# Layered trunk: two gated FFNs around a hybrid token mixer

A Trainium2 kernel in raw Bass, and a series of changes to it. Each change is traced through the code, then its result is given.

Each pass of the layer loop runs a gated FFN, a token mixer with recurrent, sliding-window and further attention branches, and a second FFN, each on a normalised copy of the residual `x_sb`. The sync engine loads weights into three `raw` slots; the scalar engine copies each slot into a rounded high part, and the vector engine subtracts to form the low part. The tensor engine builds its products with these weights from three matmuls of such parts, and works in eight PSUM banks. The pool engine writes the constants, finishes each norm's `rstd` and does part of the mixer. Each engine runs its own loop over `DEPTH`, and only semaphores order them: a `Signal` turns a layer and an index into a wait value, and a `Chain` makes an engine wait for its own previous instruction.

## The inputs

The reference program's inputs, by name, type and shape:

~~~text
x: float32 [1, 256, 1024]
ffn1_norm: float32 [2, 1024]
ffn1_w_in: float32 [2, 1024, 5632]
ffn1_w_out: float32 [2, 2816, 1024]
mix_norm: float32 [2, 1024]
mix_w_in: float32 [2, 1024, 2592]
mix_w_out: float32 [2, 1024, 1024]
rw_mu: float32 [2, 1056]
rw_w0: float32 [2, 256]
rw_w_up: float32 [2, 64, 256]
rw_a0: float32 [2, 256]
rw_a_up: float32 [2, 64, 256]
rw_g_up: float32 [2, 160, 256]
rw_k_k: float32 [2, 256]
rw_k_a: float32 [2, 256]
rw_r_k: float32 [2, 4, 64]
rw_gn_g: float32 [2, 256]
rw_gn_b: float32 [2, 256]
sw_sinks: float32 [2, 8]
ffn2_norm: float32 [2, 1024]
ffn2_w_in: float32 [2, 1024, 5632]
ffn2_w_out: float32 [2, 2816, 1024]
final_norm: float32 [1024]
~~~

## The kernel

This version passes the check below. Parts that the changes do not touch are left out, as marked.

~~~python
from contextlib import ExitStack
import concourse.bass as bass
from concourse import mybir
ALU = mybir.AluOpType
ACT = mybir.ActivationFunctionType
AX_X = mybir.AxisListType.X
F32 = mybir.dt.float32
F32R = mybir.dt.float32r
BF16 = mybir.dt.bfloat16
P = 128
BANK = 512
NORM_EPS = 1e-6
GN_EPS = 64e-5
WINDOW = 128
HD = 64
FAR = 1e30
def hybrid_trunk(
    nc, x, ffn1_norm, ffn1_w_in, ffn1_w_out, mix_norm, mix_w_in, mix_w_out, rw_mu, rw_w0, rw_w_up,
    rw_a0, rw_a_up, rw_g_up, rw_k_k, rw_k_a, rw_r_k, rw_gn_g, rw_gn_b, sw_sinks, ffn2_norm,
    ffn2_w_in, ffn2_w_out, final_norm, out,
):
    _, T, D = x.shape
    DEPTH, F, _ = ffn1_w_out.shape
    TT = T // P
    KT = D // P
    GW = 2 * P
    NG = F // GW
    C = rw_w0.shape[1]
    CT = C // P
    NH = C // HD
    SB = NH * HD
    LORA = rw_w_up.shape[1]
    GATE = rw_g_up.shape[1]
    GH = GATE // 2
    SWH = sw_sinks.shape[1]
    SWKV = 2
    GRP = SWH // SWKV
    SCALE = HD ** -0.5
    E05 = 0.6065306597126334
    assert T == 2 * P and F % GW == 0 and CT == 2 and NH == 4 and LORA == 64
    RW0 = 3 * SB
    SW0 = RW0 + 3 * C + 2 * LORA + GATE
    IN_COLS = [
# ... lines 44 to 51 left out
    NIN = len(IN_COLS)
    OUT_KT = [0, 4, 6, 2]
    NMIX = NIN + len(OUT_KT)
    SLOTS = 3
    MIX_USES = [len(range(s, NMIX, SLOTS)) for s in range(SLOTS)]
    USES = [2 * NG + m for m in MIX_USES]
    PIECE = [KT * max(n for _, n in IN_COLS[s::SLOTS]) for s in range(SLOTS)]
    NORMS = 3
    ctx = ExitStack()
    with ctx:
        def sb(name, shape, dt=F32):
            return ctx.enter_context(nc.sbuf_tensor(name, shape, dt))
        class Signal:
            def __init__(self, name, per_layer, before=0, step=1):
                self.sem = ctx.enter_context(nc.semaphore(name))
                self.per_layer, self.before, self.step = per_layer, before, step
            def __call__(self, layer, n):
                return self.sem, (layer * self.per_layer + (n + self.before)) * self.step
        class Chain(Signal):
            def __init__(self, name, per_layer):
                super().__init__(name, per_layer)
                self.n = 0
            def link(self, eng, layer, instruction):
                self.n += 1
                instruction.then_inc(self.sem, 1)
                eng.wait_ge(*self(layer, self.n))
            def ended(self):
                assert self.n == self.per_layer, (self.n, self.per_layer)
        x_sb = sb("x_sb", [P, TT, D])
        xs = sb("xs", [P, TT, D])
        gain = sb("gain", [P, D])
        ssq = sb("ssq", [P, TT])
        meansq = sb("meansq", [P, TT])
        rstd = sb("rstd", [P, TT])
        eps = sb("eps", [P, 8])
        gn_eps = sb("gn_eps", [P, 8])
        minus_half = sb("minus_half", [P, 8])
        act_hi = sb("act_hi", [P, KT, T], F32R)
        act_lo = sb("act_lo", [P, KT, T], F32R)
        raw = [sb(f"raw{s}", [P, PIECE[s]]) for s in range(SLOTS)]
# ... lines 92 to 96 left out
        hid_lo = sb("hid_lo", [P, 2, T], F32R)
        ident = sb("ident", [P, P])
        ones = sb("ones", [P, P])
        suffix = sb("suffix", [P, P])
        head_ones = sb("head_ones", [P, P])
        head_of = sb("head_of", [P, 2])
        before = sb("before", [P, 3 * P], BF16)
        not_before = sb("not_before", [P, 3 * P], BF16)
        pair_mask = sb("pair_mask", [P, 2, 2, P], BF16)
        LEVELS = [2 ** i for i in range(7)]
# ... lines 107 to 129 left out
        NZ = 2
# ... lines 131 to 181 left out
        bonus_v = view(xs_flat, 2 * NZ * W3, TT, C)
        swk = view(krk, NZ * W3, 2, T)
        swv = view(krk, NZ * W3 + 2 * T, TT, SWKV * HD)
        sw_max3 = sb("sw_max3", [P, SWH, 3])
        sw_max = sb("sw_max", [P, 2, SWH])
        sw_neg = sb("sw_neg", [P, 2, SWH])
        sw_es = sb("sw_es", [P, 2, SWH])
        sw_den = sb("sw_den", [P, 2, SWH])
        bank = [ctx.enter_context(nc.psum_tensor(f"bank{i}", [P, BANK], F32)) for i in range(8)]
        GATE_B, UP_B, Y_B = bank[0], bank[1], bank[2:6]
        TR_B = [bank[6], bank[7], bank[0], bank[1]]
        consts = ctx.enter_context(nc.semaphore("consts"))
        consts_ready = ctx.enter_context(nc.semaphore("consts_ready"))
        slots_free = ctx.enter_context(nc.semaphore("slots_free"))
        x_loaded = ctx.enter_context(nc.semaphore("x_loaded"))
        stored = ctx.enter_context(nc.semaphore("stored"))
        loaded = [Signal(f"loaded{s}", USES[s], step=16) for s in range(SLOTS)]
        hi_ready = [Signal(f"hi_ready{s}", USES[s]) for s in range(SLOTS)]
        split_ready = [Signal(f"split_ready{s}", USES[s], before=1) for s in range(SLOTS)]
        used = [Signal(f"used{s}", USES[s], before=1) for s in range(SLOTS)]
        NPAR = 14
        gain_loaded = Signal("gain_loaded", NORMS, step=16)
        params = Signal("params", NPAR, step=16)
        params_pool = Signal("params_ready", 2)
        x_ready = Signal("x_ready", NORMS * TT, before=TT)
        ssq_ready = Signal("ssq_ready", NORMS * TT)
        rstd_ready = Signal("rstd_ready", NORMS * TT)
        xs_ready = Signal("xs_ready", NORMS * TT, before=1)
        xt_ready = Signal("xt_ready", NORMS * 4)
# ... lines 211 to 216 left out
        y_ready = Signal("y_ready", NORMS)
        pool_chain = Chain("pool_chain", 8)
        act_chain = Chain("act_chain", 5)
        dve_chain = Chain("dve_chain", 41)
# ... lines 221 to 281 left out
        TILE_PAIRS = 3
# ... lines 283 to 286 left out
        rwt_split = Signal("rwt_split", TT)
        def mix_use(m):
            return m % SLOTS, NG + m // SLOTS
        def ffn_use(ffn, slot, i):
            return (0 if ffn == 0 else NG + MIX_USES[slot]) + i
        def block3(t, n, width):
            return t[:, 0:n * width].rearrange("p (k c) -> p k c", k=n)
        def wide(t):
            return t[:].rearrange("p a b -> p (a b)")
        block = ctx.enter_context(nc.Block())
        @block.sync
        def _(sp):
            sp.dma_start(x_sb[:], x.rearrange("b (t p) d -> p (b t) d", p=P)).then_inc(x_loaded, 16)
            def gain_load(layer, norm, w):
                sp.wait_ge(slots_free, 1)
                sp.wait_ge(*xs_ready(layer, norm * TT))
                sp.dma_start(gain[:], w.to_broadcast([P, D])).then_inc(gain_loaded.sem, 16)
            def row(w, layer):
                return w[bass.ds(layer, 1), :]
            def load(layer, slot, use, dst, src):
                sp.wait_ge(slots_free, 1)
                sp.wait_ge(*split_ready[slot](layer, use))
                sp.dma_start(dst, src).then_inc(loaded[slot].sem, 16)
            def load_in(layer, ffn, w, slot, i):
                src = w.rearrange("l (k p) c -> l p k c", p=P)
                col = slot * F + i * GW
                load(layer, slot, ffn_use(ffn, slot, i), block3(raw[slot], KT, GW),
                     src[layer, :, :, bass.ds(col, GW)])
            def load_down(layer, ffn, w, i):
                src = w.rearrange("l (g k p) c -> l p g k c", k=2, p=P)
                load(layer, 2, ffn_use(ffn, 2, i), block3(raw[2], 2, D), src[layer, :, i, :, :])
            def ffn_loads(layer, ffn, w_in, w_out):
                load_in(layer, ffn, w_in, 0, 0)
                load_in(layer, ffn, w_in, 1, 0)
                load_down(layer, ffn, w_out, 0)
                load_in(layer, ffn, w_in, 0, 1)
                load_in(layer, ffn, w_in, 1, 1)
                with sp.Fori(1, NG - 1) as i:
                    load_down(layer, ffn, w_out, i)
                    load_in(layer, ffn, w_in, 0, i + 1)
                    load_in(layer, ffn, w_in, 1, i + 1)
                load_down(layer, ffn, w_out, NG - 1)
            def param_loads(layer):
                def par(dst, src):
                    sp.dma_start(dst, src).then_inc(params.sem, 16)
                rkv = slice(0, 3 * C)
                wa = slice(3 * C, 3 * C + 2 * LORA)
                with nc.allow_non_contiguous_dma(reason="parameters of a few hundred bytes"):
                    par(p_mu[:, 0:6], rw_mu[bass.ds(layer, 1), rkv].rearrange("a (c p) -> p (a c)", p=P))
                    par(p_mu[:, 6:7], rw_mu[bass.ds(layer, 1), wa].rearrange("a p -> p a"))
                    par(p_mug[:], rw_mu[bass.ds(layer, 1), 3 * C + 2 * LORA:]
                        .rearrange("a (c p) -> p (a c)", p=GH))
                    for n, w in enumerate((rw_w0, rw_a0, rw_k_k, rw_k_a)):
                        par(p_vec[:, n, :], row(w, layer).rearrange("a (c p) -> p (a c)", p=P))
                    par(p_vec[:, 4, :], rw_r_k[bass.ds(layer, 1), :, :]
                        .rearrange("a (c h) d -> (h d) (a c)", c=CT))
                par(wa_up[0:LORA, :], rw_w_up[layer, :, :])
                par(wa_up[LORA:P, :], rw_a_up[layer, :, :])
                par(g_up[:], rw_g_up.rearrange("l (j p) c -> l p j c", p=GH)[layer, :, :, :])
                par(gn[:, 0, :], row(rw_gn_g, layer).to_broadcast([P, C]))
                par(gn[:, 1, :], row(rw_gn_b, layer).to_broadcast([P, C]))
                par(sinks[:], row(sw_sinks, layer).to_broadcast([P, SWH]))
            def mixer_loads(layer):
                w_in = mix_w_in.rearrange("l (k p) c -> l p k c", p=P)
                w_out = mix_w_out.rearrange("l (k p) c -> l p k c", p=P)
                for m in range(NMIX):
                    slot, use = mix_use(m)
                    if m < NIN:
                        c0, n = IN_COLS[m]
                        load(layer, slot, use, block3(raw[slot], KT, n), w_in[layer, :, :, c0:c0 + n])
                    else:
                        kt = OUT_KT[m - NIN]
                        load(layer, slot, use, block3(raw[slot], 2, D), w_out[layer, :, kt:kt + 2, :])
            with sp.Fori(0, DEPTH) as layer:
                gain_load(layer, 0, row(ffn1_norm, layer))
                ffn_loads(layer, 0, ffn1_w_in, ffn1_w_out)
# ... lines 363 to 366 left out
                ffn_loads(layer, 1, ffn2_w_in, ffn2_w_out)
            gain_load(DEPTH, 0, final_norm.rearrange("(a d) -> a d", a=1))
            sp.wait_ge(*xs_ready(DEPTH, TT))
            sp.dma_start(out.rearrange("b (t p) d -> p (b t) d", p=P), xs[:]).then_inc(stored, 16)
            sp.wait_ge(stored, 16)
        @block.gpsimd
        def _(pool):
            n_const = [0]
            def const(instruction):
                n_const[0] += 1
                instruction.then_inc(consts, 1)
                pool.wait_ge(consts, n_const[0])
            def keep(t, pattern, base, channel, fill=0.0):
                const(pool.affine_select(t, t, pattern, ALU.is_ge, fill, base, channel))
            const(pool.memset(ones[:], 1.0))
            for t in (ident, suffix, head_ones):
                const(pool.tensor_copy(t[:], ones[:]))
            keep(ident[:], [[1, P]], 0, -1)
            keep(ident[:], [[-1, P]], 0, 1)
            keep(suffix[:], [[-1, P]], 0, 1)
            keep(head_ones[:], [[-HD, 2], [0, HD]], 0, 1)
            keep(head_ones[:], [[HD, 2], [0, HD]], HD - 1, -1)
            const(pool.tensor_copy(head_of[:], head_ones[:].rearrange("p (h d) -> p h d", h=2)[:, :, 0]))
            const(pool.memset(before[:], 1.0))
            const(pool.memset(not_before[:], 0.0))
            for lo in (0, 2 * P):
                keep(before[:, lo:lo + P], [[1, P]], -1, -1)
                keep(not_before[:, lo:lo + P], [[1, P]], -1, -1, -FAR)
            const(pool.memset(pair_mask[:], 1.0))
            keep(pair_mask[:, :, 0, :], [[0, 2], [1, P]], -1, -1)
            keep(pair_mask[:, :, 1, :], [[0, 2], [1, P]], 0, -1)
            const(pool.memset(level_mask[:], 0.0))
            const(pool.memset(level0_t[:], 0.0))
            for i, n in enumerate(LEVELS):
                first = level_mask[:, i, :].rearrange("p (b r u) -> p b r u", r=2, u=n)[:, :, 0, :]
                const(pool.memset(first, 1.0))
                keep(first, [[-2 * n, P // (2 * n)], [0, n]], -n, 1)
                keep(first, [[2 * n, P // (2 * n)], [0, n]], 2 * n - 1, -1)
            second = level0_t[:].rearrange("p (b r) -> p b r", r=2)[:, :, 1]
            const(pool.memset(second, 1.0))
            keep(second, [[-2, P // 2]], 0, 1)
            keep(second, [[2, P // 2]], 0, -1)
            const(pool.iota(dist[:, 0:P], [[-1, P]], 0, 1, allow_small_or_imprecise_dtypes=True))
            const(pool.iota(dist[:, P:], [[-1, 2 * P]], P, 1, allow_small_or_imprecise_dtypes=True))
            keep(dist[:, 0:P], [[-1, P]], 0, 1, FAR)
            keep(dist[:, P:], [[-1, 2 * P]], P, 1, FAR)
            keep(dist[:, P:], [[1, 2 * P]], WINDOW - 1 - P, -1, FAR)
            const(pool.memset(s0[:], 0.0))
            const(pool.memset(eps[:], NORM_EPS))
            const(pool.memset(gn_eps[:], GN_EPS))
            pool.memset(minus_half[:], -0.5).then_inc(consts_ready, 1)
            pool.wait_ge(consts_ready, 1)
            def norm_rstd(layer, norm):
                for t in range(TT):
                    pool.wait_ge(*ssq_ready(layer, norm * TT + t + 1))
                    ms = meansq[:, t:t + 1]
                    ins = pool.tensor_tensor(ms, ssq[:, t:t + 1], eps[:, 0:1], ALU.add)
                    yield ins
                    pool.tensor_tensor(rstd[:, t:t + 1], ms, minus_half[:, 0:1], ALU.pow) \
                        .then_inc(rstd_ready.sem, 1)
            def rstd_of(layer, norm):
                for ins in norm_rstd(layer, norm):
                    pool_chain.link(pool, layer, ins)
            def mixer(layer):
                for n, t in enumerate((lora_p[:, 0:1], gate_p[:, :, 0:1], k_p[:, :, 0:1], r_p[:, :, 0:1],
                                       v_p[:, :, 0:1], cum[:, :, 0:1])):
                    pool.memset(t, 0.0).then_inc(zeroed.sem, 1)
                pool.wait_ge(*zeroed(layer, 6))
                def diff(m, d, src):
                    pool.tensor_tensor(d, src[..., 0:T], src[..., 1:T + 1], ALU.subtract) \
                        .then_inc(shifted.sem, 1)
                pool.wait_ge(*proj_out(layer, 1))
                diff(0, xwa, lora_p)
                pool.wait_ge(*gate_out(layer, 1))
                diff(0, xg, gate_p)
                for m, d, src in ((1, kx, k_p), (2, rx, r_p), (3, vx, v_p)):
                    pool.wait_ge(*proj_out(layer, m + 1))
                    diff(m, d[:], src)
                for h in range(NH):
                    pool.wait_ge(*sbz_read(layer, h + 1))
                    if h >= NZ:
                        pool.wait_ge(*arg_ready(layer, h + 1 - NZ))
                    pool.tensor_tensor(z_m[:, h % NZ, :], z_s[:, h % NZ, :], not_before[:], ALU.add) \
                        .then_inc(sbm_ready.sem, 1)
                pool.wait_ge(*bonus_ready(layer, 1))
                pool.wait_ge(*v_ready(layer, 1))
                pool.tensor_tensor(
                    bonus_v[:].rearrange("p q (h d) -> p (q h) d", h=NH),
                    v_tok[:].rearrange("p q (h d) -> p (q h) d", h=NH),
                    bonus[:].rearrange("p q h -> p (q h)").unsqueeze(2).to_broadcast([P, TT * NH, HD]),
                    ALU.mult).then_inc(bonus_v_ready.sem, 1)
                for q in range(TT):
                    pool.wait_ge(*y_var(layer, q + 1))
                    pool_chain.link(pool, layer, pool.tensor_tensor(
                        y_rstd[:, q, :], y_rstd[:, q, :], gn_eps[:, 0:NH], ALU.add))
                    pool.tensor_tensor(y_rstd[:, q, :], y_rstd[:, q, :], minus_half[:, 0:NH], ALU.pow) \
                        .then_inc(y_rstd_ready.sem, 1)
            with pool.Fori(0, DEPTH) as layer:
                rstd_of(layer, 0)
                rstd_of(layer, 1)
                mixer(layer)
                rstd_of(layer, 2)
            pool_chain.ended()
            pool_chain.n = 0
            rstd_of(DEPTH, 0)
        @block.scalar
        def _(act):
            def hi(layer, slot, use, n):
                act.wait_ge(*loaded[slot](layer, use + 1))
                act.wait_ge(*used[slot](layer, use))
                act.copy(w_hi[slot][:, 0:n], raw[slot][:, 0:n]).then_inc(hi_ready[slot].sem, 1)
            def ffn_hi(layer, ffn, slot, i):
                hi(layer, slot, ffn_use(ffn, slot, i), KT * GW)
            def mix_hi(layer, m):
                slot, use = mix_use(m)
                hi(layer, slot, use, KT * IN_COLS[m][1] if m < NIN else 2 * D)
            def norm_squares(layer, norm):
                for t in range(TT):
                    act.wait_ge(*x_ready(layer, (norm - 1) * TT + t + 1))
                    act.activation(xs[:, t, :], x_sb[:, t, :], ACT.Square, scale=D ** -0.5,
                                   accum_out=ssq[:, t:t + 1]).then_inc(ssq_ready.sem, 1)
            def norm_hi(layer, norm):
                for b in range(4):
                    t, k0 = b // 2, 4 * (b % 2)
                    act.wait_ge(*xt_ready(layer, norm * 4 + b + 1))
                    act.copy(act_hi[:, k0:k0 + 4, t * P:(t + 1) * P],
                             TR_B[b][:].rearrange("p (k t) -> p k t", k=4)).then_inc(act_hi_ready.sem, 1)
            def ffn(layer, ffn):
                def gate(i):
                    n = ffn * NG + i
                    act.wait_ge(*used[0](layer, ffn_use(ffn, 0, i) + 1))
                    if not isinstance(i, int) or i > 0:
                        act.wait_ge(*hid_ready(layer, n))
                    act.activation(silu[:], GATE_B[:], ACT.Silu).then_inc(silu_ready.sem, 1)
                ffn_hi(layer, ffn, 0, 0)
                norm_squares(layer, 2 * ffn)
                ffn_hi(layer, ffn, 1, 0)
                norm_hi(layer, 2 * ffn)
                gate(0)
                ffn_hi(layer, ffn, 0, 1)
                ffn_hi(layer, ffn, 1, 1)
                with act.Fori(1, NG - 1) as i:
                    ffn_hi(layer, ffn, 2, i - 1)
                    gate(i)
                    ffn_hi(layer, ffn, 0, i + 1)
                    ffn_hi(layer, ffn, 1, i + 1)
                ffn_hi(layer, ffn, 2, NG - 2)
                gate(NG - 1)
                ffn_hi(layer, ffn, 2, NG - 1)
            def piece_out(layer, m):
                slot, use = mix_use(m)
                act.wait_ge(*used[slot](layer, use + 1))
# ... lines 519 to 524 left out
                def two(b):
                    return bank[b][:].rearrange("p (c t) -> p c t", c=2)
# ... lines 527 to 579 left out
                def sb_exp(h):
                    i = h % NZ
                    act.wait_ge(*arg_ready(layer, h + 1))
                    act.activation(sb_w[:, i, :], z_e[:, i, :], ACT.Exp).then_inc(sbw_ready.sem, 1)
                def tiles_hi(pair, k0, n_out, signal):
                    act.wait_ge(*signal(layer, n_out))
                    act.copy(act_hi[:, k0:k0 + 2, :], two(0)).then_inc(pair_hi.sem, 1)
                def sw_sink():
                    act.wait_ge(*sw_max_ready(layer, 1))
                    act.activation(sw_es[:], sw_es[:], ACT.Exp).then_inc(sw_es_ready.sem, 1)
# ... lines 590 to 615 left out
                            tiles_hi(1 + h, 4 + 2 * h, 4 * (h + 1), swo_out)
                mix_hi(layer, 13)
                def sa_out_(q):
                    act.wait_ge(*sa_out(layer, q + 1))
                    act.copy(sa[:, q, :], bank[7][:, 0:C]).then_inc(sa_ready.sem, 1)
                sa_out_(0)
                sa_out_(1)
                for q in range(TT):
                    act.wait_ge(*rwt_out(layer, q + 1))
                    act.copy(act_hi[:, 2:4, q * P:(q + 1) * P],
                             bank[6 + q][:, 0:2 * P].rearrange("p (c t) -> p c t", c=CT)) \
                        .then_inc(rwt_hi.sem, 1)
            with act.Fori(0, DEPTH) as layer:
                ffn(layer, 0)
                mix_hi(layer, 0)
                mix_hi(layer, 1)
                norm_squares(layer, 1)
                mix_hi(layer, 2)
                norm_hi(layer, 1)
                mixer(layer)
                ffn(layer, 1)
            norm_squares(DEPTH, 0)
            act_chain.ended()
        @block.vector
        def _(dve):
            def lo(layer, slot, use, n):
                dve.wait_ge(*hi_ready[slot](layer, use + 1))
                dve.tensor_tensor(w_lo[slot][:, 0:n], raw[slot][:, 0:n],
                                  w_hi[slot][:, 0:n].bitcast(F32), ALU.subtract) \
                    .then_inc(split_ready[slot].sem, 1)
            def ffn_lo(layer, ffn, slot, i):
                lo(layer, slot, ffn_use(ffn, slot, i), KT * GW)
            def mix_lo(layer, m):
                slot, use = mix_use(m)
                lo(layer, slot, use, KT * IN_COLS[m][1] if m < NIN else 2 * D)
            def norm_scale(layer, norm):
                dve.wait_ge(*gain_loaded(layer, norm + 1))
                for t in range(TT):
                    dve.wait_ge(*rstd_ready(layer, norm * TT + t + 1))
                    dve.scalar_tensor_tensor(xs[:, t, :], x_sb[:, t, :], rstd[:, t:t + 1], gain[:],
                                             ALU.mult, ALU.mult).then_inc(xs_ready.sem, 1)
            def norm_lo(layer, norm):
                for b in range(4):
                    t, k0 = b // 2, 4 * (b % 2)
                    dst = (slice(None), slice(k0, k0 + 4), slice(t * P, (t + 1) * P))
                    dve.wait_ge(*act_hi_ready(layer, norm * 4 + b + 1))
                    dve.tensor_tensor(act_lo[dst], TR_B[b][:].rearrange("p (k t) -> p k t", k=4),
                                      act_hi[dst].bitcast(F32), ALU.subtract).then_inc(act_ready.sem, 1)
            def residual(layer, norm, scale, last_slot, last_use):
                for t in range(TT):
                    if t == 0:
                        dve.wait_ge(*y_ready(layer, norm + 1))
                    else:
                        dve.wait_ge(*used[last_slot](layer, last_use + 1))
                    for half in range(2):
                        cols = slice(half * BANK, (half + 1) * BANK)
                        ins = dve.scalar_tensor_tensor(x_sb[:, t, cols], Y_B[2 * t + half][:], scale,
                                                       x_sb[:, t, cols], ALU.mult, ALU.add)
                    ins.then_inc(x_ready.sem, 1)
            def ffn(layer, ffn):
                def hidden(i):
                    n = ffn * NG + i
                    dve.wait_ge(*silu_ready(layer, n + 1))
                    dve.wait_ge(*used[1](layer, ffn_use(ffn, 1, i) + 1))
                    if not isinstance(i, int) or i > 0:
                        dve.wait_ge(*hid_split(layer, n))
                    dve.tensor_tensor(hid[:], UP_B[:], silu[:], ALU.mult).then_inc(hid_ready.sem, 1)
                def hidden_split(i):
                    n = ffn * NG + i
                    dve.wait_ge(*hid_ready(layer, n + 1))
                    dve.wait_ge(*used[2](layer, ffn_use(ffn, 2, i)))
                    dve.tensor_copy(wide(hid_hi), hid[:]).then_inc(hid_hi_ready.sem, 1)
                    dve.wait_ge(*hid_hi_ready(layer, n + 1))
                    dve.tensor_tensor(wide(hid_lo), hid[:], wide(hid_hi).bitcast(F32), ALU.subtract) \
                        .then_inc(hid_split.sem, 1)
                ffn_lo(layer, ffn, 0, 0)
                norm_scale(layer, 2 * ffn)
                ffn_lo(layer, ffn, 1, 0)
                norm_lo(layer, 2 * ffn)
                ffn_lo(layer, ffn, 0, 1)
                hidden(0)
                ffn_lo(layer, ffn, 1, 1)
                with dve.Fori(1, NG - 1) as i:
                    hidden_split(i - 1)
                    ffn_lo(layer, ffn, 2, i - 1)
                    ffn_lo(layer, ffn, 0, i + 1)
                    hidden(i)
                    ffn_lo(layer, ffn, 1, i + 1)
                hidden_split(NG - 2)
                ffn_lo(layer, ffn, 2, NG - 2)
                hidden(NG - 1)
                ffn_lo(layer, ffn, 2, NG - 1)
                hidden_split(NG - 1)
            def mixer(layer):
                def link(ins):
                    dve_chain.link(dve, layer, ins)
# ... lines 712 to 719 left out
                def chan(n, c):
                    return p_vec[:, n, c:c + 1]
# ... lines 722 to 747 left out
                dve.wait_ge(*kk_sum(layer, 1))
                dve.tensor_scalar(kk_norm[:], bank[5][:], 1e-24, None, ALU.max).then_inc(kk_max.sem, 1)
                dve.wait_ge(*sig_ready(layer, 3))
                link(dve.tensor_scalar(sig_a[:], sig_a[:], 0.5, 0.5, ALU.mult, ALU.add))
# ... lines 752 to 763 left out
                def chunks(t):
                    return t[:].rearrange("p c (q t) -> p (c q) t", q=TT)
# ... lines 766 to 781 left out
                def mat4(q):
                    return slice(q * NH, (q + 1) * NH)
                def four(b):
                    return b[:].rearrange("p (h t) -> p h t", h=NH)
                def over4(m):
                    return m.unsqueeze(1).to_broadcast([P, NH, P])
# ... lines 788 to 820 left out
                def sw_bias(h):
                    slope = 2.0 ** (-8.0 * (h + 1) / SWH)
                    dve.wait_ge(*swz_out(layer, h + 1))
                    dve.scalar_tensor_tensor(sw_p[:, h, :], dist[:], -slope, bank[6 + h % NZ][:, 0:3 * P],
                                             ALU.mult, ALU.add).then_inc(swz_ready.sem, 1)
                    dve.wait_ge(*swz_ready(layer, h + 1))
                    ins = dve.tensor_reduce(sw_max3[:, h, :], sw_p[:, h, :].rearrange("p (b s) -> p b s", b=3),
# ... lines 828 to 848 left out
                for slot in range(NSLOT):
                    lev, phase = slot // 2 + 1, slot % 2
                    for q in range(TT):
# ... lines 852 to 854 left out
                        if phase == 0:
                            dve.wait_ge(*off_out(layer, n))
                            dve.tensor_tensor(off[:, mat4(q), :], four(bank[2 + q]),
                                              over4(level_mask[:, lev, :]), ALU.mult) \
                                .then_inc(off_ready.sem, 1)
                        else:
                            dve.wait_ge(*inv_out(layer, n))
                            if lev < len(LEVELS) - 1:
# ... lines 863 to 881 left out
                def negate_rhs(q):
                    dve.wait_ge(*rhs_out(layer, q + 1))
                    dve.tensor_scalar(rhs[:, q, :], bank[6][:, 0:C], -1.0, None, ALU.mult) \
                        .then_inc(rhs_ready.sem, 1)
                def heads(t, q):
                    return t[:, q, :].rearrange("p (h d) -> p h d", h=NH)
                def per_head(t, q):
                    return t[:, q, :].unsqueeze(2).to_broadcast([P, NH, HD])
                def group_norm(q):
                    y = bank[q][:, 0:C].rearrange("p (h d) -> p h d", h=NH)
                    dve.wait_ge(*yr_out(layer, q + 1))
                    link(dve.tensor_reduce(y_sum[:, q, :], y, AX_X, ALU.add))
                    link(dve.tensor_scalar(y_sum[:, q, :], y_sum[:, q, :], -1.0 / HD, None, ALU.mult))
                    link(dve.tensor_tensor(heads(y_c, q), y, per_head(y_sum, q), ALU.add))
                    link(dve.scalar_tensor_tensor(y_sq[:, q, :], y_c[:, q, :], 1.0 / HD, y_c[:, q, :],
                                                  ALU.mult, ALU.mult))
                    dve.tensor_reduce(y_rstd[:, q, :], heads(y_sq, q), AX_X, ALU.add) \
                        .then_inc(y_var.sem, 1)
                def gate_heads(q):
                    dve.wait_ge(*y_rstd_ready(layer, q + 1))
                    link(dve.tensor_tensor(heads(y_c, q), heads(y_c, q), per_head(y_rstd, q), ALU.mult))
                    link(dve.tensor_tensor(y_c[:, q, :], y_c[:, q, :], gn[:, 0, :], ALU.mult))
                    link(dve.tensor_tensor(y_c[:, q, :], y_c[:, q, :], gn[:, 1, :], ALU.add))
                    dve.wait_ge(*bonus_v_ready(layer, 1))
                    link(dve.tensor_tensor(y_c[:, q, :], y_c[:, q, :], bonus_v[:, q, :], ALU.add))
                    dve.wait_ge(*g_ready(layer, 1))
                    dve.tensor_tensor(y_c[:, q, :], y_c[:, q, :], g_tok[:, q, :], ALU.mult) \
# ... lines 909 to 912 left out
                for h in range(NH):
                    c, ch = h // 2, slice(HD * (h % 2), HD * (h % 2) + HD)
                    ins = dve.tensor_scalar(s0[ch, c, h % 2, :],
                                            bank[1][ch, BANK - C + c * HD:BANK - C + (c + 1) * HD],
                                            hop_decay[ch, c:c + 1], None, ALU.mult)
                ins.then_inc(s0_ready.sem, 1)
                group_norm(0)
# ... lines 920 to 922 left out
                group_norm(1)
                gate_heads(1)
                for q in range(TT):
                    dve.wait_ge(*rwt_hi(layer, q + 1))
                    dst = (slice(None), slice(2, 4), slice(q * P, (q + 1) * P))
                    dve.tensor_tensor(act_lo[dst], bank[6 + q][:, 0:2 * P].rearrange("p (c t) -> p c t", c=CT),
                                      act_hi[dst].bitcast(F32), ALU.subtract).then_inc(rwt_split.sem, 1)
            for s in range(SLOTS):
                dve.engine_nop().then_inc(split_ready[s].sem, 1)
                dve.engine_nop().then_inc(used[s].sem, 1)
            dve.engine_nop().then_inc(xs_ready.sem, 1)
            dve.engine_nop().then_inc(slots_free, 1)
            dve.wait_ge(x_loaded, 16)
            for _ in range(TT):
                dve.engine_nop().then_inc(x_ready.sem, 1)
            with dve.Fori(0, DEPTH) as layer:
                ffn(layer, 0)
                mix_lo(layer, 0)
                mix_lo(layer, 1)
                residual(layer, 0, 0.5, 2, ffn_use(0, 2, NG - 1))
                norm_scale(layer, 1)
                mix_lo(layer, 2)
                norm_lo(layer, 1)
                dve.wait_ge(*params(layer, NPAR))
                dve.tensor_scalar(p_half[:], p_vec[:, 0:2, :], 0.5, None, ALU.mult).then_inc(params_pool.sem, 1)
                dve.tensor_scalar(p_1mka[:], p_vec[:, 3, :], -1.0, 1.0, ALU.mult, ALU.add) \
                    .then_inc(params_pool.sem, 1)
                dve.wait_ge(*params_pool(layer, 2))
                dve.wait_ge(consts_ready, 1)
                mixer(layer)
                residual(layer, 1, 1.0, *mix_use(NMIX - 1))
                ffn(layer, 1)
                residual(layer, 2, 0.5, 2, ffn_use(1, 2, NG - 1))
            dve_chain.ended()
            norm_scale(DEPTH, 0)
        @block.tensor
        def _(pe):
            def parts(out_, w_parts, x_parts, w_at, x_at, first, last, w_stationary):
                w, a = [t[w_at] for t in w_parts], [t[x_at] for t in x_parts]
                for n, (i, j) in enumerate(((0, 0), (0, 1), (1, 0))):
                    lhs, rhs_ = (w[i], a[j]) if w_stationary else (a[i], w[j])
                    ins = pe.matmul(out_, lhs, rhs_, start=first and n == 0, stop=last and n == 2)
                return ins
            def weights(slot, n, width):
                return [block3(t[slot], n, width) for t in (w_hi, w_lo)]
            act_parts = [act_hi[:], act_lo[:]]
            ALL = slice(None)
            def feature_major(slot, width, col, m, out_):
                for k in range(KT):
                    ins = parts(out_, weights(slot, KT, width), act_parts, (ALL, k, slice(col, col + m)),
                                (ALL, k, ALL), k == 0, k == KT - 1, True)
                return ins
            def token_major(slot, width, col, n, t, out_):
# ... lines 976 to 978 left out
                return ins
            def norm_turn(layer, norm):
                for b in range(4):
                    t, k0 = b // 2, 4 * (b % 2)
                    if b % 2 == 0:
                        pe.wait_ge(*xs_ready(layer, norm * TT + t + 1))
                    for k in range(4):
                        ins = pe.transpose(TR_B[b][:, k * P:(k + 1) * P],
                                           xs[:, t, (k0 + k) * P:(k0 + k + 1) * P], ident[:])
                    ins.then_inc(xt_ready.sem, 1)
                pe.wait_ge(*act_ready(layer, norm * 4 + 4))
            def ffn(layer, ffn):
                def product(slot, i, out_):
                    pe.wait_ge(*split_ready[slot](layer, ffn_use(ffn, slot, i) + 1))
                    for j in range(2):
                        ins = feature_major(slot, GW, j * P, P, out_[:, j * T:(j + 1) * T])
                    ins.then_inc(used[slot].sem, 1)
                def up_and_gate(i, first=False):
                    n = ffn * NG + i
                    if not first:
                        pe.wait_ge(*silu_ready(layer, n))
                    product(0, i, GATE_B)
                    if not first:
                        pe.wait_ge(*hid_ready(layer, n))
                    product(1, i, UP_B)
                def down(i, first=False, last=False):
                    pe.wait_ge(*hid_split(layer, ffn * NG + i + 1))
                    pe.wait_ge(*split_ready[2](layer, ffn_use(ffn, 2, i) + 1))
                    for t in range(TT):
                        for half in range(2):
                            for j in range(2):
                                ins = parts(Y_B[2 * t + half][:], weights(2, 2, D), [hid_hi[:], hid_lo[:]],
                                            (ALL, j, slice(half * BANK, (half + 1) * BANK)),
                                            (ALL, j, slice(t * P, (t + 1) * P)),
                                            first and j == 0, last and j == 1, False)
                            if last and half == 1 and t < TT - 1:
                                ins.then_inc(y_ready.sem, 1)
                    ins.then_inc(used[2].sem, 1)
                norm_turn(layer, 2 * ffn)
                up_and_gate(0, first=True)
                up_and_gate(1)
                down(0, first=True)
                with pe.Fori(2, NG) as i:
                    up_and_gate(i)
                    down(i - 1)
                down(NG - 1, last=True)
            def mixer(layer):
# ... lines 1026 to 1091 left out
                def head(n):
                    q, h = n // NH, n % NH
                    return q, h, slice(HD * (h % 2), HD * (h % 2) + HD), (h // 2) * TT + q
# ... lines 1095 to 1127 left out
                def values(out_, v0, v1, probs):
                    pe.matmul(out_[:, 0:T], v0, probs[:, 0:T], start=True, stop=False)
                    return pe.matmul(out_[:, P:T], v1, probs[:, T:3 * P], start=False, stop=True)
# ... lines 1131 to 1203 left out
                def project_back(m, t):
                    slot, use = mix_use(m)
                    k0 = OUT_KT[m - NIN]
                    if t == 0:
                        pe.wait_ge(*split_ready[slot](layer, use + 1))
                    for half in range(2):
                        for j in range(2):
                            ins = parts(Y_B[2 * t + half][:], weights(slot, 2, D), act_parts,
                                        (ALL, j, slice(half * BANK, (half + 1) * BANK)),
                                        (ALL, k0 + j, slice(t * P, (t + 1) * P)),
                                        m == NIN and j == 0, m == NMIX - 1 and j == 1, False)
                    if t == 0:
                        if m == NMIX - 1:
                            ins.then_inc(y_ready.sem, 1)
                    else:
                        ins.then_inc(used[slot].sem, 1)
                def from_state(q, h, which, out_):
# ... lines 1221 to 1224 left out
                def solve_rhs(q):
                    if q == 0:
                        pe.wait_ge(*swt_ready(layer, SWH))
                    else:
                        pe.wait_ge(*s0_ready(layer, 1))
                    for h in range(NH):
# ... lines 1231 to 1262 left out
                def turn_heads(q):
# ... lines 1264 to 1266 left out
                    for c in range(CT):
                        ins = pe.transpose(bank[6 + q][:, c * P:(c + 1) * P], y_c[:, q, c * P:(c + 1) * P],
                                           ident[:])
                    ins.then_inc(rwt_out.sem, 1)
                pe.wait_ge(*inv_ready(layer, TT * len(LEVELS)))
# ... lines 1272 to 1278 left out
                project_back(11, 0)
                solve_rhs(1)
                project_back(11, 1)
                solve(1)
                project_back(12, 0)
                read_out(1)
                turn_heads(0)
                project_back(12, 1)
                turn_heads(1)
                for q in range(TT):
                    pe.wait_ge(*rwt_split(layer, q + 1))
                    project_back(13, q)
            pe.wait_ge(consts_ready, 1)
            with pe.Fori(0, DEPTH) as layer:
                ffn(layer, 0)
                norm_turn(layer, 1)
                mixer(layer)
                ffn(layer, 1)
SLOT = [
    [("sbz", 0), ("sbz", 1)],
    [("sbi", 0), ("sbi", 1)],
    [("sbv", 0), ("sbv", 1), ("sbz", 2), ("sbz", 3)],
    [("sbi", 2), ("sbi", 3)],
    [("sbv", 2), ("sbv", 3), ("swz", 0), ("swz", 1)],
    [("sbout", 0), ("swz", 2), ("swz", 3)],
    [("swz", 4), ("swz", 5)],
    [("swz", 6), ("swz", 7), ("swmax", 0)],
    [("swe", 0), ("swe", 1), ("swe", 2), ("swe", 3)],
    [("swn", 0), ("swe", 4), ("swe", 5), ("swe", 6), ("swe", 7)],
# ... lines 1308 to 1311 left out
NSLOT = len(SLOT)
_INS = ["x", "ffn1_norm", "ffn1_w_in", "ffn1_w_out", "mix_norm", "mix_w_in", "mix_w_out", "rw_mu", "rw_w0",
        "rw_w_up", "rw_a0", "rw_a_up", "rw_g_up", "rw_k_k", "rw_k_a", "rw_r_k", "rw_gn_g", "rw_gn_b",
        "sw_sinks", "ffn2_norm", "ffn2_w_in", "ffn2_w_out", "final_norm"]
def kernel(**inputs):
# ... lines 1317 to 1321 left out
    for name in _INS:
        a = np.ascontiguousarray(inputs[name])
        arrays[f"in_{name}"] = a
        args.append(nc.dram_tensor(f"in_{name}", a.shape, mybir.dt.from_np(a.dtype), kind="ExternalInput").ap())
    x = arrays["in_x"]
    args.append(nc.dram_tensor("out_y", x.shape, mybir.dt.from_np(x.dtype), kind="ExternalOutput").ap())
# ... lines 1328 to 1331 left out
~~~

## The check

Each version is built for the chip and then run in the instruction-level simulator with its race detector on. The run must end, and the outputs must be finite and agree with the reference within bounds. A version can fail by a data race (a PSUM bank conflict among them), a semaphore race, a deadlock, NaN or inf, wrong values, a read of memory that it has not written, or a refusal by the build. The simulator fills memory that was never written with NaN and refuses most reads of bytes that still belong to an earlier tile.

## Change 1, to the kernel above

This one passes the check and is taken as given; a later change starts from it.

~~~diff
--- before.py
+++ after.py
@@ -75,8 +75,8 @@
                 self.n += 1
                 instruction.then_inc(self.sem, 1)
                 eng.wait_ge(*self(layer, self.n))
-            def ended(self):
-                assert self.n == self.per_layer, (self.n, self.per_layer)
+            def ended(self, ahead=0):
+                assert self.n == self.per_layer + ahead, (self.n, self.per_layer)
         x_sb = sb("x_sb", [P, TT, D])
         xs = sb("xs", [P, TT, D])
         gain = sb("gain", [P, D])
~~~

## Change 2, on top of change 1

~~~diff
--- before.py
+++ after.py
@@ -191,6 +191,7 @@
         GATE_B, UP_B, Y_B = bank[0], bank[1], bank[2:6]
         TR_B = [bank[6], bank[7], bank[0], bank[1]]
         consts = ctx.enter_context(nc.semaphore("consts"))
+        ident_ready = ctx.enter_context(nc.semaphore("ident_ready"))
         consts_ready = ctx.enter_context(nc.semaphore("consts_ready"))
         slots_free = ctx.enter_context(nc.semaphore("slots_free"))
         x_loaded = ctx.enter_context(nc.semaphore("x_loaded"))
@@ -296,7 +297,6 @@
         block = ctx.enter_context(nc.Block())
         @block.sync
         def _(sp):
-            sp.dma_start(x_sb[:], x.rearrange("b (t p) d -> p (b t) d", p=P)).then_inc(x_loaded, 16)
             def gain_load(layer, norm, w):
                 sp.wait_ge(slots_free, 1)
                 sp.wait_ge(*xs_ready(layer, norm * TT))
@@ -318,13 +318,13 @@
             def ffn_loads(layer, ffn, w_in, w_out):
                 load_in(layer, ffn, w_in, 0, 0)
                 load_in(layer, ffn, w_in, 1, 0)
-                load_down(layer, ffn, w_out, 0)
                 load_in(layer, ffn, w_in, 0, 1)
                 load_in(layer, ffn, w_in, 1, 1)
+                load_down(layer, ffn, w_out, 0)
                 with sp.Fori(1, NG - 1) as i:
-                    load_down(layer, ffn, w_out, i)
                     load_in(layer, ffn, w_in, 0, i + 1)
                     load_in(layer, ffn, w_in, 1, i + 1)
+                    load_down(layer, ffn, w_out, i)
                 load_down(layer, ffn, w_out, NG - 1)
             def param_loads(layer):
                 def par(dst, src):
@@ -378,11 +378,25 @@
                 pool.wait_ge(consts, n_const[0])
             def keep(t, pattern, base, channel, fill=0.0):
                 const(pool.affine_select(t, t, pattern, ALU.is_ge, fill, base, channel))
+            def rstd_of(layer, norm, chained_at=None):
+                for t in range(TT):
+                    pool.wait_ge(*ssq_ready(layer, norm * TT + t + 1))
+                    ms = meansq[:, t:t + 1]
+                    pool_chain.link(pool, layer if chained_at is None else chained_at,
+                                    pool.tensor_tensor(ms, ssq[:, t:t + 1], eps[:, 0:1], ALU.add))
+                    pool.tensor_tensor(rstd[:, t:t + 1], ms, minus_half[:, 0:1], ALU.pow) \
+                        .then_inc(rstd_ready.sem, 1)
+            const(pool.memset(eps[:], NORM_EPS))
+            const(pool.memset(minus_half[:], -0.5))
+            const(pool.memset(ident[:], 1.0))
+            keep(ident[:], [[1, P]], 0, -1)
+            pool.affine_select(ident[:], ident[:], [[-1, P]], ALU.is_ge, 0.0, 0, 1) \
+                .then_inc(ident_ready, 1)
+            pool.wait_ge(ident_ready, 1)
+            rstd_of(0, 0)
             const(pool.memset(ones[:], 1.0))
-            for t in (ident, suffix, head_ones):
+            for t in (suffix, head_ones):
                 const(pool.tensor_copy(t[:], ones[:]))
-            keep(ident[:], [[1, P]], 0, -1)
-            keep(ident[:], [[-1, P]], 0, 1)
             keep(suffix[:], [[-1, P]], 0, 1)
             keep(head_ones[:], [[-HD, 2], [0, HD]], 0, 1)
             keep(head_ones[:], [[HD, 2], [0, HD]], HD - 1, -1)
@@ -412,21 +426,8 @@
             keep(dist[:, P:], [[-1, 2 * P]], P, 1, FAR)
             keep(dist[:, P:], [[1, 2 * P]], WINDOW - 1 - P, -1, FAR)
             const(pool.memset(s0[:], 0.0))
-            const(pool.memset(eps[:], NORM_EPS))
-            const(pool.memset(gn_eps[:], GN_EPS))
-            pool.memset(minus_half[:], -0.5).then_inc(consts_ready, 1)
+            pool.memset(gn_eps[:], GN_EPS).then_inc(consts_ready, 1)
             pool.wait_ge(consts_ready, 1)
-            def norm_rstd(layer, norm):
-                for t in range(TT):
-                    pool.wait_ge(*ssq_ready(layer, norm * TT + t + 1))
-                    ms = meansq[:, t:t + 1]
-                    ins = pool.tensor_tensor(ms, ssq[:, t:t + 1], eps[:, 0:1], ALU.add)
-                    yield ins
-                    pool.tensor_tensor(rstd[:, t:t + 1], ms, minus_half[:, 0:1], ALU.pow) \
-                        .then_inc(rstd_ready.sem, 1)
-            def rstd_of(layer, norm):
-                for ins in norm_rstd(layer, norm):
-                    pool_chain.link(pool, layer, ins)
             def mixer(layer):
                 for n, t in enumerate((lora_p[:, 0:1], gate_p[:, :, 0:1], k_p[:, :, 0:1], r_p[:, :, 0:1],
                                        v_p[:, :, 0:1], cum[:, :, 0:1])):
@@ -462,13 +463,11 @@
                     pool.tensor_tensor(y_rstd[:, q, :], y_rstd[:, q, :], minus_half[:, 0:NH], ALU.pow) \
                         .then_inc(y_rstd_ready.sem, 1)
             with pool.Fori(0, DEPTH) as layer:
-                rstd_of(layer, 0)
                 rstd_of(layer, 1)
                 mixer(layer)
                 rstd_of(layer, 2)
-            pool_chain.ended()
-            pool_chain.n = 0
-            rstd_of(DEPTH, 0)
+                rstd_of(layer + 1, 0, chained_at=layer)
+            pool_chain.ended(ahead=TT)
         @block.scalar
         def _(act):
             def hi(layer, slot, use, n):
@@ -625,6 +624,8 @@
                     act.copy(act_hi[:, 2:4, q * P:(q + 1) * P],
                              bank[6 + q][:, 0:2 * P].rearrange("p (c t) -> p c t", c=CT)) \
                         .then_inc(rwt_hi.sem, 1)
+            for t in range(TT):
+                act.dma_start(x_sb[:, t, :], x[0, t * P:(t + 1) * P, :]).then_inc(x_loaded, 16)
             with act.Fori(0, DEPTH) as layer:
                 ffn(layer, 0)
                 mix_hi(layer, 0)
@@ -932,7 +933,7 @@
                 dve.engine_nop().then_inc(used[s].sem, 1)
             dve.engine_nop().then_inc(xs_ready.sem, 1)
             dve.engine_nop().then_inc(slots_free, 1)
-            dve.wait_ge(x_loaded, 16)
+            dve.wait_ge(x_loaded, 16 * TT)
             for _ in range(TT):
                 dve.engine_nop().then_inc(x_ready.sem, 1)
             with dve.Fori(0, DEPTH) as layer:
@@ -1288,10 +1289,11 @@
                 for q in range(TT):
                     pe.wait_ge(*rwt_split(layer, q + 1))
                     project_back(13, q)
-            pe.wait_ge(consts_ready, 1)
+            pe.wait_ge(ident_ready, 1)
             with pe.Fori(0, DEPTH) as layer:
                 ffn(layer, 0)
                 norm_turn(layer, 1)
+                pe.wait_ge(consts_ready, 1)
                 mixer(layer)
                 ffn(layer, 1)
 SLOT = [
~~~

The change has the scalar engine load `x_sb` in two transfers, builds `ident` early under `ident_ready`, moves each layer's first `rstd_of` ahead of its loop pass, and reorders `ffn_loads`. Two things are to be checked: whether each `pool_chain` wait equals the increments issued by then in every layer, and whether the order in `ffn_loads` agrees with the order in which `split_ready` frees the slots.

Each `rstd_of` makes `TT` = 2 links and the pool engine's `mixer` makes 2. `rstd_of(0, 0)` issues links 1 and 2 before the loop. A pass over layer L issues eight: 3 to 8, then 9 and 10 under `chained_at=layer`. The semaphore stands at 2 + 8L before that pass, so its j-th link raises it to 8L + 2 + j. The wait is `layer * self.per_layer` plus n, also 8L + 2 + j. They agree in every layer, and `ended(ahead=TT)` compares 10 with 8 + 2.

Write (slot, use). The sync engine loads (0,0), (1,0), (0,1), (1,1), (2,0), then per trip (0,i+1), (1,i+1), (2,i). `ffn_hi` and `ffn_lo` take the same first four, then per trip (2,i-1), (0,i+1), (1,i+1). Unrolled, these are one list, ending in (2,NG-1), and the tensor engine's `up_and_gate` and `down` use the slots in the same order. A load waits for its slot's previous split, an earlier entry or one from before the list, so no split waits on a load queued behind it.

The vector engine waits for `16 * TT` = 32, the full sum of both transfers into `x_sb`. `ident_ready` precedes the first transpose, and `consts_ready` precedes `mixer`.

Verdict: it passes the check.

Result: the version passed the check.

## Change 3, on top of change 2

~~~diff
--- before.py
+++ after.py
@@ -1289,11 +1289,10 @@
                 for q in range(TT):
                     pe.wait_ge(*rwt_split(layer, q + 1))
                     project_back(13, q)
-            pe.wait_ge(ident_ready, 1)
+            pe.wait_ge(consts_ready, 1)
             with pe.Fori(0, DEPTH) as layer:
                 ffn(layer, 0)
                 norm_turn(layer, 1)
-                pe.wait_ge(consts_ready, 1)
                 mixer(layer)
                 ffn(layer, 1)
 SLOT = [
~~~

The tensor engine now waits for `consts_ready` once before its layer loop, in place of `ident_ready` there and `consts_ready` before `mixer` in each layer. Two things are to be checked: whether the pool engine can reach its `consts_ready` increment, past `rstd_of(0, 0)`, without anything from the tensor engine, and whether that increment comes after every write to `ident` and the other constants the tensor engine reads.

`rstd_of(0, 0)` waits for `ssq_ready` at 1 and 2, which the scalar engine's `norm_squares` raises. Before it stands `ffn_hi(layer, ffn, 0, 0)`, needing 16 on `loaded[0]` and 1 on `used[0]`. The sync engine issues that load after waits for 1 on `slots_free`, `xs_ready` and `split_ready[0]`. All these ones come from the vector engine's opening `engine_nop` lines. `x_ready` follows 32 on `x_loaded`, supplied by the scalar engine's own two transfers. The scalar engine's first wait on the tensor engine, for `xt_ready` in `norm_hi`, comes after `norm_squares`. The pool engine therefore gets past `rstd_of(0, 0)` while the tensor engine is still parked.

The increment sits on `pool.memset(gn_eps[:], GN_EPS)`, the last constant written. Every earlier `const` call waits for its own count on `consts`. The final `affine_select` on `ident` is outside that count, but `pool.wait_ge(ident_ready, 1)` follows it directly. All other constant writes have thus completed before this `memset` issues, and a single wait for 1 before the loop covers the transposes and `mixer` in every layer.

Verdict: it passes the check.

Result: the version passed the check.

## Change 4, to the kernel above

~~~diff
--- before.py
+++ after.py
@@ -625,6 +625,8 @@
                     act.copy(act_hi[:, 2:4, q * P:(q + 1) * P],
                              bank[6 + q][:, 0:2 * P].rearrange("p (c t) -> p c t", c=CT)) \
                         .then_inc(rwt_hi.sem, 1)
+            for t in range(TT):
+                act.dma_start(x_sb[:, t, :], x[0, t * P:(t + 1) * P, :]).then_inc(x_loaded, 16)
             with act.Fori(0, DEPTH) as layer:
                 ffn(layer, 0)
                 mix_hi(layer, 0)
~~~

The scalar engine now issues one transfer per token tile from `x` into `x_sb` before its layer loop, each adding 16 to `x_loaded`, while the sync engine's load remains. Two things are to be checked: whether the writes to `x_sb` by the two engines' transfers are ordered wherever they overlap, and whether `dve.wait_ge(x_loaded, 16)` covers every transfer into `x_sb` before `x_ready` is raised.

`x_sb` is `[P, TT, D]`. The sync engine's first instruction, `sp.dma_start(x_sb[:], ...)`, writes all of it. The scalar engine's new loop stands before its `Fori` and writes `x_sb[:, t, :]` for t = 0 and 1, which together is again all of it. No wait precedes either engine's transfers. The DMA page of the Trainium skill says that nothing but a waited completion semaphore orders such transfers, and here they sit on the queues of two engines. The scalar engine's write of tile 0 therefore overlaps the sync engine's write unordered: a data race on `x_sb`. Both carry the same tokens of `x`, so this overlap alone would leave a chip with the right bytes; the detector rejects it regardless.

`x_loaded` now receives 3 × 16 = 48, while `dve.wait_ge(x_loaded, 16)` passes at 16, which increments from any of the three transfers can fill. `x_ready` can then rise over bytes not yet landed, a second fault that could harm a chip. The overlapping writes are met first, because they are issued with no wait, whereas the vector engine's wait needs 16 completions.

Verdict: it fails with a data race.

Result: the version failed with a data race.

~~~text
RaceCondition: Single-core race (core 0)
WRITE(x_sb) without proper synchronization with prior op WRITE(x_sb) that updates x_loaded to 16, but this WRITE only waited on x_loaded >= 0. Both are SDMA packets (numbered per (queue, engine) ring, over the whole run, in the order their producers registered them): prior is packets on HWDGE queue of SP (qSPDynamicHW) engines 0,1,2,3,4,5,6,7,8,9,10,11,12,13,14,15 (#0 on engine 0); current is packets on HWDGE queue of Activation (qActDynamicHW) engines 0,1,2,3,4,5,6,7,8,9,10,11,12,13,14,15 (#0 on engine 0): different DMA queues, and nothing but a waited semaphore orders packets across queues.  [cut]
[cut]
~~~
